# A change to a kernel

A Trainium2 kernel in raw Bass. Each change is traced through the code before it is run; then its result is given, and at the end why.

## The inputs

From the reference program:

~~~python
D_MODEL = 1024
BATCH = 1
SEQ = 512
DEPTH = 1
N_META = 16
GRID_W = 64
NA_WIN_ROWS = 8
NA_WIN_COLS = 16
NA_HEADS = 8
NA_HEAD_DIM = 64
NA_WIDTH = NA_HEADS * NA_HEAD_DIM
GLA_HEADS = 4
GLA_DK = 64
GLA_DV = 128
GLA_KW = GLA_HEADS * GLA_DK
GLA_VW = GLA_HEADS * GLA_DV
GLA_GATE_RANK = 16
GLA_GATE_TAU = 16.0
GLA_CHUNK = 64
MIX_WIDTH = NA_WIDTH + GLA_VW
IN_COLS = 3 * NA_WIDTH + 2 * GLA_KW + 2 * GLA_VW + 2 * GLA_GATE_RANK
D_FF = 2816
CONV_W = 3
RMS_EPS = 1e-6
HEAD_DIM = 64
ATTN_Q_HEADS = D_MODEL // (2 * HEAD_DIM)
ATTN_KV_HEADS = ATTN_Q_HEADS // 4
ATTN_GROUP = ATTN_Q_HEADS // ATTN_KV_HEADS
ATTN_WIDTH = ATTN_Q_HEADS * HEAD_DIM
KV_WIDTH = ATTN_KV_HEADS * HEAD_DIM
WINDOW = 128
BLOCK = 128
ROPE_THETA = 500000.0
ROT_DIM = HEAD_DIM // 4
RWKV_HEADS = D_MODEL // (2 * HEAD_DIM)
RWKV_WIDTH = RWKV_HEADS * HEAD_DIM
DECAY_RANK = 64
ICLR_RANK = 64
GATE_RANK = 128
N_BRANCH = 2
D_FF_2 = 4 * D_MODEL
PLE_DIM = 256
NORM_EPS = 1e-6
GN_EPS = 64e-5
O_Q = 0
def setup_inputs(seed=0):
    out = dict(first_inputs(seed))
    for name, value in second_inputs(seed + 1).items():
        if name != "x":
            out[name + "_2"] = value
    return out
def setup_inputs(seed=0):
    import zlib
    import numpy as np
    out = dict(_drawn_inputs(seed))
    spreads = {}
    factors = {'ffn_conv_b': 3.225,
     'norm_mix_2': 3.439,
     'q_norm_2': 8.0,
     'k_norm_2': 8.0,
     'sink_2': 8.0,
     'w2_2': 6.412,
     'k_k_2': 38.4,
     'k_a_2': 4.629,
     'lnx_w_2': 43.816,
     'lnx_b_2': 64.0,
     'norm_ple_2': 200.0,
     'norm_ffn_2': 8.0,
     'p_2': 6.623,
     'w_ple_gate_2': 8.0,
     'w_ple_2': 6.61}
    for name, (base, spread) in spreads.items():
        noise = np.random.default_rng([zlib.crc32(name.encode()), seed]).standard_normal(out[name].shape)
        drawn = base * np.exp(spread * noise) if base else spread * noise
        out[name] = __import__('jax').numpy.asarray(drawn.astype(out[name].dtype))
    for name, factor in factors.items():
        out[name] = (out[name] * factor).astype(out[name].dtype)
    return out
~~~

## The kernel

This version passes the check below. Parts that the changes do not touch are left out, as marked.

~~~python
import numpy as np
import concourse.bass as bass
from concourse import mybir
from contextlib import ExitStack
F32 = mybir.dt.float32
F32R = mybir.dt.float32r
U8 = mybir.dt.uint8
ALU = mybir.AluOpType
ACT = mybir.ActivationFunctionType
X = mybir.AxisListType.X
P = 128
D = 1024
KT = D // P
META = 16
GRID = 512
L = META + GRID
HALF = L // 2
NEAR = GRID + 2
SLOT = 256
EPS = 1e-6
NA_H, NA_D = 8, 64
# ... lines 22 to 63 left out
def shape_constants():
# ... lines 65 to 97 left out
    for k in range(LEVELS):
        block = (p >> (k + 1)) == (f >> (k + 1))
# ... lines 100 to 105 left out
class Phase:
    def __init__(self, n0, c0, count, tiles, before):
        self.n0, self.c0, self.count, self.tiles, self.before = n0, c0, count, tiles, before
# ... lines 109 to 111 left out
    def end(self):
        return self.done(self.count - 1)
# ... lines 114 to 117 left out
class Ring:
    def __init__(self, ctx, nc, tag):
        def sem(name):
            return nc.alloc_semaphore(f"{tag}_{name}")
        def sb(name, dt):
            return ctx.enter_context(nc.sbuf_tensor(f"{tag}_{name}", [P, 2, KT * SLOT], dt))
        self.raw, self.hi, self.lo = sb("w_raw", F32), sb("w_hi", F32R), sb("w_lo", F32R)
# ... lines 125 to 127 left out
        self.tile_done = sem("tile_done")
        self.tile_free = sem("tile_free")
        self.phases = []
    def phase(self, count, tiles=2):
        before = self.phases[-1] if self.phases else None
# ... lines 133 to 137 left out
def each_slot(eng, ph, body):
    def peeled(j):
        body(j, (ph.n0 + j) // 2, (ph.n0 + j) % 2)
    head = 2 + ph.n0 % 2
# ... lines 142 to 153 left out
def load_phase(sp, R, ph, src, size=KT * SLOT):
# ... lines 155 to 159 left out
def hi_slot(act, nc, R, q, r, free, size=KT * SLOT):
# ... lines 161 to 168 left out
def lo_slot(dve, nc, R, q, r, size=KT * SLOT):
# ... lines 170 to 177 left out
    nc.tensor.matmul(out, w_hi, u_hi, start=start, stop=False)
    nc.tensor.matmul(out, w_lo, u_hi, start=False, stop=False)
    return nc.tensor.matmul(out, w_hi, u_lo, start=False, stop=stop)
# ... lines 181 to 190 left out
def gemm_slot(pe, nc, R, ph, j, q, r, u_hi, u_lo, outs, rows=range(KT), cols=SLOT, ready=None, then=None):
    pe.wait_ge(R.split, 2 * q + r + 1)
    for m in range(ph.tiles):
# ... lines 194 to 199 left out
        for part, (out, tok) in enumerate(outs[place]):
# ... lines 201 to 206 left out
        last.then_inc(R.tile_done, 1)
        if then:
            then(m)
def norm_square(act, nc, x, sq, free, squared, tokens, loaded):
    for k in range(KT):
# ... lines 212 to 215 left out
        nc.scalar.activation(sq[:, k % 2, 0:tokens], x[:, k, :], ACT.Square).then_inc(squared, 1)
# ... lines 217 to 219 left out
        for out, tok in outs:
            last = nc.tensor.matmul(out, ones, sq[:, k % 2, tok], start=k == 0, stop=k == KT - 1)
        last.then_inc(summed, 1)
def add_squares(pool, nc, sq, total, squared, added, n=0, count=KT - 1):
    for k in range(count):
        pool.wait_ge(squared, KT * n + k + 1)
        if k:
            pool.wait_ge(added, count * n + k)
            nc.gpsimd.tensor_tensor(total, total, sq[:, k % 2, :], ALU.add).then_inc(added, 1)
# ... lines 229 to 232 left out
        last = nc.tensor.matmul(out[0:n, j:j + 1], sq[:, n * j:n * j + n], C("ones")[:, 0:1], start=start and j == 0, stop=stop and j == groups - 1)
    return last
def spread_tokens(pe, nc, C, outs, diag, n, groups):
    for j in range(groups):
        out = outs[j * len(outs) // groups]
        c0 = n * (j % (groups // len(outs)))
        last = nc.tensor.matmul(out[:, c0:c0 + n], C("ones")[0:n, :], diag[0:n, j, :], start=True, stop=True)
# ... lines 240 to 243 left out
def ahead_hi(act, nc, R, n, free):
    if n < slots_in(R):
        hi_slot(act, nc, R, n // 2, n % 2, free)
# ... lines 247 to 253 stand in the diff
        def sb(name, shape, dt=F32):
            return ctx.enter_context(nc.sbuf_tensor(f"m_{name}", shape, dt))
        def gain(name, k=0):
            at = PARAMS[name][0] + k
# ... lines 258 to 264 stand in the diff
        tmp = sb("tmp", [P, 2, 512])
        at = sb("at", [P, 2, 2, 2, P])
# ... lines 267 to 269 left out
        sm = sb("sm", [META, 8, META])
        pm = sb("pm", [META, P])
        st = sb("st", [P, 96])
        bank = ctx.enter_context(nc.psum_tensor("m_bank", [P, 8, 512], F32))
        bias_rows = nc.dram_tensor("bias_rows", (P, NA_H, 3 * P), F32).ap()
        v_rows = nc.dram_tensor("v_rows", (GRID, 512), F32).ap()
        eye = C("ident")
# ... lines 277 to 279 left out
        sq = flat[:, 0:2 * L].rearrange("p (a b) -> p a b", a=2)
        unit, rs = flat[:, 2 * L:3 * L], flat[:, 3 * L:4 * L]
# ... lines 282 to 285 left out
        inner_bias = work
        edge_bias = state_flat[:, 0:2 * NA_H * (2 * P + META)].rearrange("p (a b c) -> p a b c", a=2, b=NA_H)
# ... lines 288 to 299 stand in the diff
        size = [P] * 4 + [META]
        tok = [slice(META + P * t, META + P * t + P) for t in range(4)] + [slice(0, META)]
        chunks = [[(0, 1 + 2 * t), (1, 2 + 2 * t)] for t in range(4)] + [[(0, 0)]]
        rows = lambda half, n: slice(64 * half, 64 * half + min(n, CH))
        LA = lambda t: vg[0:size[t], t, 0:512]
        NEGATIVE = lambda t: acc[0:size[t], 4 + t if t < 4 else 0, 0:512]
        V = lambda t, rr, h0, h1: vg[rr, t, 512 + h0 * P:512 + h1 * P]
        QD = lambda hp, i, tk: h[hp, i, tk]
        QK = 8
        halves = [slice(0, HALF), slice(HALF, L)]
# ... lines 310 to 312 left out
        quarters = lambda a: a.rearrange("p (a b) -> p a b", a=4)
# ... lines 314 to 321 left out
        oi_done, oi_read, ds_done, ds_read, scan = (sem(x) for x in ("oi_done", "oi_read", "ds_done", "ds_read", "scan"))
        in_done, o_sum, osq, osq_sum = (sem(x) for x in ("in_done", "o_sum", "osq", "osq_sum"))
        g_std, g_rs, on2, ot2, mix_hi2, mix_lo2 = (sem(x) for x in ("g_std", "g_rs", "on2", "ot2", "mix_hi2", "mix_lo2"))
# ... lines 325 to 330 left out
        ms_done, ms, mp_done, mt_done, mt_copied, mo_done, mo_read = (
            sem(x) for x in ("ms_done", "ms", "mp_done", "mt_done", "mt_copied", "mo_done", "mo_read"))
        ss_done, na_std, na_rs, diag_done, ot_done, mix_hi, mix_lo = (
            sem(x) for x in ("ss_done", "na_std", "na_rs", "diag_done", "ot_done", "mix_hi", "mix_lo"))
# ... lines 335 to 341 left out
        points += [(("scan", 0), 70)] + [(("states", t), 10) for t in range(5)] + [(("norm", 0), 50)]
        points += [(("masks", hh), 12) for hh in range(NA_H)]
        points += [(("last", 0), sum(length) - sum(count for _, count in points))]
# ... lines 345 to 348 left out
            finished[name] = sum(1 for g in range(TILES) if sum(length[0:g + 1]) <= total)
        def slot_at(g):
# ... lines 351 to 361 stand in the diff
            nc.vector.tensor_reduce(ssq[0:n, t, :], tmp[0:n, t % 2, :].rearrange("p (a b) -> p a b", a=4), X, ALU.add).then_inc(osq_sum, 1)
        def out_bank(t):
            return bank[:, 2 + t if t < 4 else 1, :].rearrange("p (a b) -> p a b", a=4)[:, :, 0:size[t]]
        def gbuf(t):
            return acc[:, 0:4, META + P * t:META + P * t + P]
# ... lines 367 to 379 left out
        def _(sp):
# ... lines 381 to 394 left out
            for j in range(2):
                load_rows(wo_gla.n0 + j, j, 4)
                sp.wait_ge(R.tile_free, tm_na.c0 + 5 * j + 4)
                f = slice(256 * j, 256 * j + 256)
                sp.dma_start(v_rows.rearrange("(t p) n -> p t n", p=P)[:, :, f], vg[:, 0:4, f]).then_inc(v_out, 16)
                sp.wait_ge(v_out, 16 * (j + 1))
                for r in range(NA_ROWS):
                    src = v_rows[64 * r:64 * r + 64, f].rearrange("(c w) n -> w c n", c=4)
                    sp.dma_start(near_v[WIN * r:WIN * r + WIN, :, f], src).then_inc(v_turned, 16)
# ... lines 404 to 409 stand in the diff
            rp = io["rpb"]
            for hh in range(NA_H):
                for a in range(NA_ROWS):
                    src = bass.AP(tensor=rp.tensor, offset=(hh * RPB_R + a) * PAD_C + 2 * WIN,
# ... lines 414 to 416 left out
            pool.wait_ge(bias_spread, 16 * NA_ROWS * NA_H)
# ... lines 418 to 423 left out
        def _(pe):
# ... lines 425 to 429 left out
            for k in range(KT):
                pe.wait_ge(u_done, k + 1)
                for r, c0, n, b in first_tiles:
# ... lines 433 to 436 left out
                    if k == KT - 1:
                        last.then_inc(R.tile_done, 1)
            pe.wait_ge(R.split, fm_gla.n0 + 2)
            for m in range(2):
# ... lines 441 to 447 left out
                last.then_inc(R.tile_done, 1)
            def token_tile(out, r, t):
                n, tk = size[t], tok[t]
                for k in range(KT):
# ... lines 452 to 457 left out
                    if k == KT - 1:
                        last.then_inc(R.tile_done, 1)
# ... lines 460 to 553 left out
            pe.wait_ge(scan, 28)
# ... lines 555 to 572 left out
            pe.wait_ge(R.tile_free, fm_na.end())
# ... lines 574 to 579 left out
            pe.wait_ge(ms, 1)
            pe.wait_ge(o_sum, 10)
            for t in range(5):
                n = size[t]
                pe.wait_ge(on2, t + 1)
                for f in range(4):
                    last = nc.tensor.transpose(out_bank(t)[:, f, :], V(t, slice(0, n), f, f + 1), eye[0:n, 0:n])
                last.then_inc(ot2, 1)
            pe.wait_ge(bias_loaded, 16)
# ... lines 589 to 594 stand in the diff
            def half_products():
                for g in range(KT):
                    n, m = wo_gla.n0 + g // 4, g % 4
                    r = n % 2
                    if m == 0:
# ... lines 600 to 614 stand in the diff
                                yield
            half_gemm = half_products()
            def run_half(count):
                for _ in range(count):
                    next(half_gemm)
            def scores(i):
                c, hh = divmod(i, NA_H)
# ... lines 622 to 624 left out
                else:
                    pe.wait_ge(mix_lo2, 3 + i)
# ... lines 627 to 631 left out
                else:
                    nc.tensor.matmul(bank[:, b, META:META + P * count], q, acc[hp, 4 + hh // 2, META + P * first:META + P * (first + count)],
                                     start=True, stop=True)
                    last = nc.tensor.matmul(bank[:, b, 0:META], q, acc[hp, 4 + hh // 2, 0:META], start=True, stop=True)
                last.then_inc(s_done, 1)
            def turn(i):
                count = near(i // NA_H)[1]
                pe.wait_ge(p_done, i + 1)
                if i >= 2:
                    pe.wait_ge(pt_copied, i - 1)
                    pe.wait_ge(o_read, i - 1)
# ... lines 643 to 648 stand in the diff
                nc.tensor.transpose(bank[0:META, b + 1, 0:P], s[:, i % 2, 0:META], eye).then_inc(t_done, 1)
            def values(i):
                c, hh = divmod(i, NA_H)
# ... lines 652 to 660 left out
                                     start=k == 0, stop=False)
                nc.tensor.matmul(bank[:, b, P:2 * P], ptm[:, i % 2, :], vg[:, 4, cols],
# ... lines 663 to 696 stand in the diff
            for g in range(KT):
                n, m = wo_na.n0 + g // 4, g % 4
# ... lines 699 to 703 left out
                else:
                    pe.wait_ge(R.tile_free, wo_gla.end())
# ... lines 706 to 711 left out
                last.then_inc(R.tile_done, 1)
        @block.scalar
        def _(act):
            act.dma_start(C.all[:], io["consts"]).then_inc(const_loaded, 16)
            act.dma_start(PV[:], io["params"]).then_inc(const_loaded, 16)
# ... lines 717 to 719 left out
            nc.scalar.activation(narrow(R.hi[:, 0, :]), narrow(R.raw[:, 0, :]), ACT.Copy).then_inc(R.hi_done, 1)
# ... lines 721 to 727 left out
            act.wait_ge(R.tile_done, zz.end())
# ... lines 729 to 731 left out
            for j in range(2):
                for m in range(2):
                    act.wait_ge(R.tile_done, fm_gla.c0 + 2 * j + m + 1)
# ... lines 735 to 739 left out
            for j in range(4):
                for t in range(5):
                    act.wait_ge(R.tile_done, tm_gla.c0 + 5 * j + t + 1)
# ... lines 743 to 748 left out
                if j == 1:
                    for t in range(5):
                        act.wait_ge(ab, t + 1)
                        nc.scalar.activation(LA(t), LA(t), ACT.Exp, scale=-1.0).then_inc(la_exp, 1)
# ... lines 753 to 757 left out
            def evacuate(name, skip=()):
                while taken[0] < finished[name]:
                    g = taken[0]
                    n, m = slot_at(g)
                    act.wait_ge(R.tile_done, fm_na.c0 + g + 1)
# ... lines 763 to 774 left out
            for t in range(5):
# ... lines 776 to 780 left out
                nc.scalar.activation(e_pos[:, :, 0:n], src, ACT.Exp, scale=1.0 / 16).then_inc(e_done, 1)
                nc.scalar.activation(e_neg[:, :, 0:n], src, ACT.Exp, scale=-1.0 / 16).then_inc(e_done, 1)
# ... lines 783 to 786 left out
                nc.scalar.activation(tmp[0:n, t % 2, :], vg[0:n, t, 1024:1536], ACT.Exp, scale=-1.0).then_inc(sg_exp, 1)
# ... lines 788 to 793 left out
            evacuate(("scan", 0))
            for t in range(5):
# ... lines 796 to 798 left out
                if t >= 2:
                    act.wait_ge(osq_sum, t - 1)
# ... lines 801 to 819 stand in the diff
                act.wait_ge(r_done, i + 1)
                b = 2 * (i % 2) + 1
                c0 = 64 * (hh % 2)
                nc.scalar.activation(gbuf(t)[:, hh // 2, c0:c0 + 64], bank[:, b, P + c0:P + c0 + 64], ACT.Copy,
# ... lines 824 to 829 left out
            def keep_part(g):
                act.wait_ge(R.tile_done, wo_gla.c0 + g + 1)
                nc.scalar.activation(part(g).rearrange("p (a b) -> p a b", a=2), bank[:, 6:8, 0:HALF], ACT.Copy).then_inc(R.tile_free, 1)
            def square_group(t):
                if t:
                    act.wait_ge(ss_done, t)
                act.wait_ge(o_read, NA_H * (t + 1))
                nc.scalar.activation(quarters(scratch), gbuf(t), ACT.Square, accum_out=ss[:, t:t + 1]).then_inc(ss_done, 1)
            def hi_piece(n, k, free):
                if k == 0:
                    act.wait_ge(R.loaded[n % 2], 16 * (n // 2) + 16)
                    act.wait_ge(R.tile_done, free)
                c = slice(512 * k, 512 * k + 512)
                last = nc.scalar.activation(R.hi[:, n % 2, c], R.raw[:, n % 2, c], ACT.Copy)
                if k == 3:
                    last.then_inc(R.hi_done, 1)
            for i in range(NI):
                n = P * near(i // NA_H)[1] + META
                act.wait_ge(mx_done, i + 1)
                nc.scalar.activation(s[:, i % 2, 0:n], s[:, i % 2, 0:n], ACT.Exp, bias=nm[:, i % 2:i % 2 + 1],
                                     accum_out=den[:, i:i + 1]).then_inc(p_done, 1)
                if kept_after(i - 1) is not None:
                    keep_part(kept_after(i - 1))
                if i >= 1:
# ... lines 854 to 879 stand in the diff
                    nc.scalar.activation(mixed_of(u_hi, f, t), turned_of(t, f), ACT.Copy,
                                         scale=gain("na_gain", f)).then_inc(mix_hi, 1)
            ahead_hi(act, nc, R, wo_na.n0 + 1, wo_gla.end())
            for t in range(KT):
# ... lines 884 to 886 left out
                nc.scalar.activation(psq[:, t % 2, :], acc[:, t, :], ACT.Square).then_inc(p_squared, 1)
                if t == 4:
                    ahead_hi(act, nc, R, wo_na.n0 + 2, wo_na.c0 + 4)
        @block.vector
        def _(dve):
            nc.vector.memset(vg[:, 4, 0:512], 0.0).then_inc(cleared, 1)
# ... lines 893 to 896 left out
            nc.vector.tensor_tensor(narrow(R.lo[:, 0, :]), narrow(R.raw[:, 0, :]), narrow(R.hi[:, 0, :]).bitcast(F32),
                                    ALU.subtract).then_inc(R.split, 1)
# ... lines 899 to 901 left out
            for k in range(KT + 1):
# ... lines 903 to 909 left out
                if k:
                    dve.wait_ge(u_hi_done, k)
                    nc.vector.tensor_tensor(u_lo[:, k - 1, :], sq[:, (k - 1) % 2, :], u_hi[:, k - 1, :].bitcast(F32),
                                            ALU.subtract).then_inc(u_done, 1)
            nc.vector.memset(gla_in[32:33, 4, :], 1.0).then_inc(ones_row, 1)
# ... lines 915 to 917 left out
            for j in range(4):
# ... lines 919 to 922 left out
                if j == 2:
                    for t in range(5):
                        dve.wait_ge(la_log, t + 1)
                        dve.wait_ge(below, t + 1)
                        nc.vector.tensor_tensor(LA(t), NEGATIVE(t), LA(t), ALU.subtract).then_inc(la_done, 1)
            taken = [0]
            def split_more(name):
                while taken[0] < finished[name]:
                    g = taken[0]
                    if last_of_slot(g) and g < TILES - 1:
                        ahead_lo(dve, nc, R, slot_at(g)[0] + 2)
                    taken[0] += 1
            def silu(t):
                n = size[t]
                dve.wait_ge(sg_exp, t + 1)
                nc.vector.tensor_scalar(tmp[0:n, t % 2, :], tmp[0:n, t % 2, :], 1.0, None, ALU.add).then_inc(sg, 1)
# ... lines 939 to 943 left out
            for t in range(5):
# ... lines 945 to 949 left out
                for d in range(2):
# ... lines 951 to 953 left out
                    nc.vector.tensor_tensor(k_inv[:, i, 0:n], gla_in[:, 2:4, tok[t]], e_neg[:, i, 0:n], ALU.mult).then_inc(qk, 1)
# ... lines 955 to 969 left out
                    nc.vector.tensor_copy(state[:, :, :, c, :].rearrange("p a b v -> p (a b) v"),
                                          bank[:, half, :].rearrange("p (a v) -> p a v", a=4)).then_inc(ds_read, 1)
# ... lines 972 to 978 stand in the diff
                for d in range(2):
                    c = step if d == 0 else NCH - step
                    front = c - 1 if d == 0 else c + 1
                    for fi in range(2):
                        if step > 1:
# ... lines 984 to 989 stand in the diff
                dve.wait_ge(oi_read, t + 1)
                for par in range(2):
                    o = V(t, slice(0, n), 0, 4).rearrange("p (a b c) -> p a b c", a=2, b=2)[:, :, par, :]
                    src = bank[0:n, 2 + 2 * (t % 2) + par, 0:256].rearrange("p (a c) -> p a c", a=2)
                    nc.vector.tensor_tensor(o, src, o, ALU.add).then_inc(o_sum, 1)
                split_more(("states", t))
# ... lines 996 to 999 left out
            for par in range(2):
                last = nc.vector.tensor_scalar(sm[:, par:8:2, :], bank[0:META, par, 0:64].rearrange("p (a b) -> p a b", a=4), 0.125, None, ALU.mult)
            last.then_inc(ms, 1)
            dve.wait_ge(ms, 1)
            nc.vector.tensor_reduce(mmx, sm[:], X, ALU.max).then_inc(ms, 1)
            dve.wait_ge(ms, 2)
            nc.vector.tensor_tensor(sm[:], sm[:], mmx.unsqueeze(2).broadcast_to([META, 8, META]), ALU.subtract).then_inc(ms, 1)
# ... lines 1007 to 1014 stand in the diff
                for hh in range(4):
                    last = nc.vector.scalar_tensor_tensor(V(t, slice(0, n), hh, hh + 1), V(t, slice(0, n), hh, hh + 1),
# ... lines 1017 to 1022 stand in the diff
            nc.vector.tensor_tensor(sm[:], sm[:], mmx.unsqueeze(2).broadcast_to([META, 8, META]), ALU.mult).then_inc(ms, 1)
            split_more(("norm", 0))
# ... lines 1025 to 1027 left out
            for hh in range(NA_H):
                dve.wait_ge(flipped, hh + 1)
                for dst, u0, w0, count in ((edge_bias[:, 0, hh, META:], 1, 3, 2), (edge_bias[:, 1, hh, META:], 0, 5, 2),
                                           (inner_bias[:, hh, META:], 0, 0, 3)):
                    src = bank[:, 0, 0:3 * P].rearrange("p (r g w) -> p g r w", r=NA_ROWS, g=3)[:, u0:u0 + count]
                    mask = C("near")[:, WIN * w0:WIN * (w0 + count)].rearrange("p (g w) -> p g w", g=count)
# ... lines 1034 to 1045 stand in the diff
                dve.wait_ge(t_done, i + 1)
                if i >= 2:
                    dve.wait_ge(o_done, i - 1)
                n = P * near(i // NA_H)[1]
                nc.vector.tensor_copy(pt[:, i % 2, 0:n], bank[:, 2 * (i % 2), 0:n]).then_inc(pt_copied, 1)
            def lo_piece(n, k):
                if k == 0:
                    dve.wait_ge(R.hi_done, n + 1)
                c = slice(512 * k, 512 * k + 512)
                last = nc.vector.tensor_tensor(R.lo[:, n % 2, c], R.raw[:, n % 2, c], R.hi[:, n % 2, c].bitcast(F32), ALU.subtract)
                if k == 3:
                    last.then_inc(R.split, 1)
            dve.wait_ge(no_bias, 2)
            dve.wait_ge(masked, NA_H)
            for i in range(NI):
                c, hh = divmod(i, NA_H)
# ... lines 1062 to 1065 left out
                nc.vector.scalar_tensor_tensor(s[:, i % 2, 0:n], bank[:, 4 + i % 2, 0:n], 0.125, bias_of(c, hh),
                                               ALU.mult, ALU.add).then_inc(s_read, 1)
                dve.wait_ge(s_read, i + 1)
# ... lines 1069 to 1076 stand in the diff
            dve.wait_ge(na_std, 2)
            nc.vector.reciprocal(nrs[:, 0:4], nrs[:, 0:4]).then_inc(na_rs, 1)
            nc.vector.reciprocal(nrs[0:META, 4:5], nrs[0:META, 4:5]).then_inc(na_rs, 1)
            dve.wait_ge(na_rs, 2)
            for t in range(5):
                n = size[t]
                nc.vector.tensor_scalar(diag[0:n, t, 0:n], eye[0:n, 0:n], nrs[0:n, t:t + 1], None, ALU.mult).then_inc(diag_done, 1)
# ... lines 1084 to 1090 left out
            for t in range(KT):
                dve.wait_ge(R.tile_done, wo_na.c0 + t + 1)
                b = (6, 2)[t % 2]
                nc.vector.tensor_tensor(acc[:, t, :].rearrange("p (a b) -> p a b", a=2), bank[:, b:b + 2, 0:HALF],
                                        part(t).rearrange("p (a b) -> p a b", a=2), ALU.add).then_inc(R.tile_free, 1)
# ... lines 1096 to 1098 left out
def ffn_block(nc, io, C, PV, h, rms, block, R, into, out, groups, u_hi, u_lo, acc, before):
    with ExitStack() as ctx:
        def sem(name):
            return nc.alloc_semaphore(f"f_{name}")
        def sb(name, shape, dt=F32):
            return ctx.enter_context(nc.sbuf_tensor(f"f_{name}", shape, dt))
# ... lines 1105 to 1115 left out
        bank = ctx.enter_context(nc.psum_tensor("f_bank", [P, 8, 512], F32))
# ... lines 1117 to 1120 left out
        part = NEAR // 2
        halves = [slice(L - NEAR - 1, L - part), slice(L - part - 1, L)]
# ... lines 1123 to 1135 left out
        def _(sp):
# ... lines 1137 to 1140 left out
        def _(pool):
            add_squares(pool, nc, sq, sq_sum, psquared, sq_added)
        @block.tensor
        def _(pe):
# ... lines 1145 to 1187 left out
        def _(act):
# ... lines 1189 to 1239 left out
        def _(dve):
# ... lines 1241 to 1299 left out
def attention_block(nc, io, C, PV, h, zr, attn_t, rw_t, q_t, shift, small, c2, recurrent, gate_pre, rms, block, R, qkv, mixed, gates,
                    u_hi, u_lo, acc, cleared, before):
    with ExitStack() as ctx:
        def sem(name):
            return nc.alloc_semaphore(f"a_{name}")
        def sb(name, shape, dt=F32):
            return ctx.enter_context(nc.sbuf_tensor(f"a_{name}", shape, dt))
        def gain(name, k=0):
            at = PARAMS[name][0] + k
            return PV[:, at:at + 1]
        x = h[:, :, META:L]
        u_hi, u_lo = u_hi[:, :, 0:GRID], u_lo[:, :, 0:GRID]
        tmp = acc[:, :, 0:GRID]
        stage = rw_t[:, 1:4, :]
        tok = sb("qkv", [P, NB, 768])
# ... lines 1315 to 1321 left out
        st = sb("st", [P, 160])
        nm, den, rden = st[:, 0:2], st[:, 2:34], st[:, 34:66]
        hs = st[:, 66:106].rearrange("p (a b) -> p a b", a=NB)
        bank = ctx.enter_context(nc.psum_tensor("a_bank", [P, 8, 512], F32))
# ... lines 1326 to 1372 left out
        def _(sp):
# ... lines 1374 to 1389 left out
        def _(pool):
# ... lines 1391 to 1400 left out
        def _(pe):
# ... lines 1402 to 1554 left out
        def _(act):
# ... lines 1556 to 1649 left out
            for i in range(NI):
# ... lines 1651 to 1661 left out
                nc.scalar.activation(s[:, i % 2, c0:], s[:, i % 2, c0:], ACT.Exp, bias=nm[:, i % 2:i % 2 + 1],
                                     accum_out=den[:, i:i + 1]).then_inc(p_done, 1)
# ... lines 1664 to 1672 left out
        def _(dve):
# ... lines 1674 to 1828 left out
        self.parts = (first, second)
# ... lines 1830 to 1846 left out
        self.sg, self.rate, self.cum, self.before, self.e_neg, self.kdir = (row(k) for k in range(6))
# ... lines 1848 to 1860 left out
def rwkv_block(nc, io, C, PV, w, block, before):
    with ExitStack() as ctx:
        sem = w.sem.get
        def sb(name, shape, dt=F32):
            return ctx.enter_context(nc.sbuf_tensor(f"r_{name}", shape, dt))
# ... lines 1866 to 1888 left out
        bank = ctx.enter_context(nc.psum_tensor("r_bank", [P, 8, 512], F32))
# ... lines 1890 to 1927 left out
        def _(sp):
# ... lines 1929 to 1931 left out
        def _(pe):
# ... lines 1933 to 2141 left out
        def _(act):
# ... lines 2143 to 2227 left out
        def _(dve):
# ... lines 2229 to 2401 left out
def merge_block(nc, io, C, PV, h, attn_t, rw_t, gate_pre):
    with ExitStack() as ctx:
        def sem(name):
            return nc.alloc_semaphore(f"g_{name}")
        def sb(name, shape, dt=F32):
            return ctx.enter_context(nc.sbuf_tensor(f"g_{name}", shape, dt))
        def gain(name, k=0):
            at = PARAMS[name][0] + k
            return PV[:, at:at + 1]
        R = Ring(ctx, nc, "g")
# ... lines 2412 to 2415 left out
        for _ in range(GROUPS):
# ... lines 2417 to 2421 left out
        u_hi, u_lo = sb("u_hi", [P, KT, GRID], F32R), sb("u_lo", [P, KT, GRID], F32R)
# ... lines 2423 to 2431 left out
        bank = ctx.enter_context(nc.psum_tensor("g_bank", [P, 8, 512], F32))
# ... lines 2433 to 2445 left out
        block = ctx.enter_context(nc.Block())
        @block.sync
        def _(sp):
# ... lines 2449 to 2468 left out
        def _(pool):
# ... lines 2470 to 2474 left out
        def _(pe):
# ... lines 2476 to 2506 left out
        def _(act):
# ... lines 2508 to 2568 left out
        def _(dve):
# ... lines 2570 to 2611 left out
            nc.vector.tensor_tensor(p_lo[:], p_raw[:], p_hi[:].bitcast(F32), ALU.subtract).then_inc(p_done, 1)
            add_to_x(out, 1)
            for g in range(GROUPS):
                def relu_slot(j, q, r, g=g):
# ... lines 2616 to 2619 left out
                    for m in range(2):
                        t = 2 * j + m
                        a = branch[:, 4 + t % 4, :]
                        dve.wait_ge(R.tile_done, ff1[g].c0 + t + 1)
# ... lines 2624 to 2630 left out
                        nc.vector.tensor_tensor(u_lo[:, t, :], branch[:, 12 + t % 4, :], u_hi[:, t, :].bitcast(F32),
                                                ALU.subtract).then_inc(relu_done, 1)
                each_slot(dve, ff1[g], relu_slot)
                dve.wait_ge(R.tile_free, ff1[g].end())
                add_to_x(ff2[g], 2 if g == GROUPS - 1 else None)
            def ple_slot(j, q, r):
                lo_next(dve, nc, R, ple, j, q, r)
                for t in range(KT):
                    dve.wait_ge(R.tile_done, ple.c0 + t + 1)
# ... lines 2640 to 2643 left out
            def pgate_slot(j, q, r):
                lo_next(dve, nc, R, pgate, j, q, r)
                for m in range(2):
                    t = 2 * j + m
                    dve.wait_ge(R.tile_done, pgate.c0 + t + 1)
# ... lines 2649 to 2652 left out
                    nc.vector.tensor_tensor(x[:, t, :], branch[:, t, :], x[:, t, :], ALU.add).then_inc(x_done, 1)
# ... lines 2654 to 2658 left out
        at, n = CONSTS[name]
        return self.all[:, at:at + n]
def two_layers(nc, io):
# ... lines 2662 to 2667 stand in the diff
        late = ExitStack()
        before = nc.snapshot_sems()
        right = lambda n, shape, dt=F32: late.enter_context(nc.sbuf_tensor(n, shape, dt, side="right"))
        with ExitStack() as all_stages:
            acc = late.enter_context(nc.sbuf_tensor("acc", [P, KT, L], F32))
            block = all_stages.enter_context(nc.Block())
            with ExitStack() as shared:
                R = Ring(shared, nc, "w")
                mixer = [R.phase(count, tiles) for count, tiles in ((1, 1), (2, 2), (4, 5), (4, 2), (2, 5), (2, 4), (2, 4))]
                groups = [(0, 9), (9, 8), (17, 5)]
                into, out = [], []
                for _, count in groups:
                    into.append(R.phase(count))
                    out.append(R.phase(4))
                qkv, mixed, gates = R.phase(3, 4), R.phase(7), R.phase(8)
# ... lines 2683 to 2689 stand in the diff
                zr = right("zr", [P, 14, GRID])
                q_t, shift = right("q_t", [P, 4, GRID]), right("shift", [P, 2, GRID + 2])
                small, c2 = right("small", [P, 10 * HD]), right("consts2", [P, N_CONSTS2])
                levels, masks = right("levels", [P, 2, LEVELS, NB * CH // 2], U8), right("masks", [P, len(CHUNK_MASKS), CH])
                def recurrent():
                    @block.gpsimd
                    def _(pool):
                        pool.wait_ge(R.tile_done, mixed.c0 + 2)
# ... lines 2698 to 2767 left out
    arrays, io = {}, {}
    for name, value in pack(inputs).items():
        arrays[f"in_{name}"] = value
        io[name] = nc.dram_tensor(f"in_{name}", value.shape, _mybir.dt.from_np(value.dtype), kind="ExternalInput").ap()
# ... lines 2772 to 2776 left out
~~~

## The check

Each version is built for the chip and then run in the instruction-level simulator with its race detector on. The run must end, and the outputs must be finite and agree with the reference within bounds. A version can fail by a data race, a semaphore race, a deadlock, NaN or inf, wrong values, a read of memory that it has not written, or a refusal by the build. The simulator fills memory that was never written with NaN and refuses most reads of bytes that still belong to an earlier tile. The race detector takes semaphore waits and drains, with what follows from them, as order. Queue order serves between TensorE's matmuls and transposes, except in the row-tile case below; on another engine it does not order a compute instruction's write after an earlier compute instruction's read, whatever the distance. It also counts as data races, when nothing orders them, two engines on one PSUM bank and 32-partition quadrant, reads included; two matmuls from different row tiles of one tiling mode into one bank and quadrant; and two Pool instructions in which different Q7 cores both read or both write the same 16 partitions, the cores being counted from each operand's start partition. A wait on an engine's compute instruction covers its earlier compute instructions. Most reads of SBUF or PSUM bytes last written under another tensor's name are refused, padding included.

## Change 1, to the kernel above

~~~diff
--- before.py
+++ after.py
@@ -247,7 +247,7 @@
 def ahead_lo(dve, nc, R, n):
     if n < slots_in(R):
         lo_slot(dve, nc, R, n // 2, n % 2)
-def mixer_block(nc, io, C, PV, h, block, R, phases, u_hi, u_lo, acc):
+def mixer_block(nc, io, C, PV, h, h_place, block, R, phases, u_hi, u_lo, acc):
     with ExitStack() as ctx:
         def sem(name):
             return nc.alloc_semaphore(f"m_{name}")
@@ -258,7 +258,11 @@
             return PV[:, at:at + 1]
         zz, fm_gla, tm_gla, fm_na, tm_na, wo_gla, wo_na = phases
         NCK = 1 + NCH
+        gla_place = -(-nc.sbuf_base // 32) * 32
         gla_in = sb("gla_in", [P, 5, L])
+        spare = sb("spare", [P, 2, L])
+        mix_hi_u = nc.alloc_sbuf_tensor_at("m_mix_hi", [P, 4, L], F32R, offset=h_place)
+        mix_lo_u = nc.alloc_sbuf_tensor_at("m_mix_lo", [P, 4, L], F32R, offset=gla_place)
         vg = sb("vg", [P, 5, 1536])
         work = sb("work", [P, NA_H, 3 * P + META])
         state = sb("state", [P, 2, 2, NCK, GLA_DV])
@@ -288,12 +292,13 @@
         diag = state_flat[:, 0:5 * P].rearrange("p (a b) -> p a b", a=5)
         s = at_flat[:, 0:2 * ROW].rearrange("p (a b) -> p a b", a=2)
         pt = tmp[:].rearrange("p a b -> p (a b)")[:, 0:6 * P].rearrange("p (a b) -> p a b", a=2)
-        om = gla_in[0:META, 4, 0:512]
+        om = vg[0:META, 0:4, 1040:1040 + P]
         near_v = h[:, 4:8, 0:512]
-        scratch = vg[:, 4, 1024:1536]
-        part = lambda m: vg[:, m, 512:512 + L] if m < 4 else gla_in[:, m - 4, :]
+        scratch = gla_in[:, 4, 0:512]
+        parts = [vg[:, m, 512:512 + L] for m in range(4)] + [spare[:, 0, :], spare[:, 1, :], vg[:, 4, 512:512 + L], gla_in[:, 4, :]]
+        part = lambda m: parts[m]
         nm, den, rden = st[:, 0:2], st[:, 2:34], st[:, 34:66]
-        ss, nrs = st[:, 66:71], st[:, 71:76]
+        ss, nrs, warm = st[:, 66:71], st[:, 71:76], st[:, 92:93]
         mmx, msum = st[0:META, 76:84], st[0:META, 84:92]
         psq = vg[:, 0:2, 0:L]
         sq_sum = vg[:, 4, 0:L]
@@ -351,11 +356,13 @@
             return (fm_na.n0 + g // 2, g % 2) if g < FM else (tm_na.n0 + (g - FM) // 5, (g - FM) % 5)
         def last_of_slot(g):
             return g % 2 == 1 if g < FM else (g - FM) % 5 == 4
-        FIRST = 7
-        per_step = lambda i: ((0, 3, 3), (3, 3, 3), (3, 3, 3))[(i - FIRST) % 3] if FIRST <= i < FIRST + 24 else (0, 0, 0)
+        opening_steps = [(3, 6, 3), (2, 2, 2), (2, 2, 2)]
+        steady = [(0, 0, 6), (2, 2, 2), (2, 2, 2), (2, 2, 2)]
+        closing = [(0, 0, 2)] * 3 + [(0, 2, 2), (0, 0, 2)]
+        per_step = opening_steps + 6 * steady + closing
         def kept_after(i):
-            return (i - FIRST) // 3 if FIRST <= i < FIRST + 24 and (i - FIRST) % 3 == 2 else None
-        HI_AT, LO_AT = FIRST + 12, FIRST + 17
+            return i // 4 if i % 4 == 2 and i < 27 else None
+        HI_AT, LO_AT = 15, 20
         def sum_heads(dve, t):
             n = size[t]
             dve.wait_ge(osq, t + 1)
@@ -404,6 +411,7 @@
             for j in range(2):
                 load_rows(wo_na.n0 + j, j, 0)
             sp.wait_ge(o_done, NI)
+            sp.wait_ge(R.tile_done, wo_gla.end())
             sp.dma_start(h[:], io["h"]).then_inc(h_back, 16)
         @block.gpsimd
         def _(pool):
@@ -589,6 +597,13 @@
             for hh in range(NA_H):
                 if hh:
                     pe.wait_ge(masked, hh)
+                if hh == 6:
+                    pe.wait_ge(ms, 6)
+                    pe.wait_ge(mix_lo2, 5)
+                    for head in range(NA_H):
+                        last = nc.tensor.transpose(bank[0:META, 1, head * META:head * META + META], sm[:, head, :],
+                                                   eye[0:META, 0:META])
+                    last.then_inc(mt_done, 1)
                 nc.tensor.matmul(bank[:, 0, 0:3 * P], C("flip"), inner_bias[:, hh, META:ROW], start=True, stop=True).then_inc(flipped, 1)
                 run(("masks", hh))
             run(("last", 0))
@@ -600,15 +615,13 @@
                         pe.wait_ge(R.split, n + 1)
                     if g == 0:
                         pe.wait_ge(mix_lo2, 5)
-                        pe.wait_ge(mo_read, 1)
-                    else:
-                        pe.wait_ge(R.tile_free, wo_gla.c0 + g)
+                    pe.wait_ge(R.tile_free, wo_gla.c0 + g)
                     for k in range(4):
                         c0 = 1024 * (m // 2) + k * SLOT + (m % 2) * P
-                        for left, right in ((R.hi, u_hi), (R.lo, u_hi), (R.hi, u_lo)):
-                            start, stop = k == 0 and left is R.hi and right is u_hi, k == 3 and right is u_lo
+                        for left, right in ((R.hi, mix_hi_u), (R.lo, mix_hi_u), (R.hi, mix_lo_u)):
+                            start, stop = k == 0 and left is R.hi and right is mix_hi_u, k == 3 and right is mix_lo_u
                             for i in range(2):
-                                last = nc.tensor.matmul(bank[:, 6 + i, 0:HALF], left[:, r, c0:c0 + P], right[:, 4 + k, halves[i]],
+                                last = nc.tensor.matmul(bank[:, 6 + i, 0:HALF], left[:, r, c0:c0 + P], right[:, k, halves[i]],
                                                         start=start, stop=stop)
                                 if stop and i == 1:
                                     last.then_inc(R.tile_done, 1)
@@ -643,6 +656,8 @@
                 else:
                     pe.wait_ge(masked, NA_H)
                     pe.wait_ge(mix_lo2, 5)
+                if i == 1:
+                    pe.wait_ge(mo_read, 1)
                 b = 2 * (i % 2)
                 for k in range(count):
                     nc.tensor.transpose(bank[:, b, k * P:k * P + P], s[:, i % 2, META + k * P:META + k * P + P], eye)
@@ -663,34 +678,31 @@
                                  start=False, stop=True).then_inc(o_done, 1)
             scores(0)
             for i in range(NI):
-                run_half(per_step(i)[0])
+                run_half(per_step[i][0])
                 if i + 1 < NI:
                     scores(i + 1)
-                run_half(per_step(i)[1])
+                if i == 0:
+                    pe.wait_ge(mt_copied, 1)
+                    pe.wait_ge(R.tile_free, tm_na.end())
+                    for hh in range(NA_H):
+                        last = nc.tensor.matmul(bank[0:META, 3, hh * 64:hh * 64 + 64], pm[:, hh * META:hh * META + META],
+                                                vg[0:META, 4, hh * 64:hh * 64 + 64], start=True, stop=True)
+                    last.then_inc(mo_done, 1)
+                run_half(per_step[i][1])
                 turn(i)
-                run_half(per_step(i)[2])
+                run_half(per_step[i][2])
                 if i >= 1:
                     values(i - 1)
-                if i == 2:
-                    pe.wait_ge(ms, 6)
-                    pe.wait_ge(R.tile_free, tm_na.end())
-                    for hh in range(NA_H):
-                        last = nc.tensor.transpose(bank[0:META, 6, hh * META:hh * META + META], sm[:, hh, :], eye[0:META, 0:META])
-                    last.then_inc(mt_done, 1)
-                if i == 4:
-                    pe.wait_ge(mt_copied, 1)
-                    for hh in range(NA_H):
-                        last = nc.tensor.matmul(bank[0:META, 7, hh * 64:hh * 64 + 64], pm[:, hh * META:hh * META + META],
-                                                vg[0:META, 4, hh * 64:hh * 64 + 64], start=True, stop=True)
-                    last.then_inc(mo_done, 1)
             values(NI - 1)
+            for _ in half_gemm:
+                pass
             pe.wait_ge(o_read, NI)
             pe.wait_ge(s_read, NI)
             pe.wait_ge(diag_done, 5)
             for t in range(5):
                 n = size[t]
                 for f in range(4):
-                    left = gbuf(t)[:, f, :] if t < 4 else om[:, f * P:f * P + P]
+                    left = gbuf(t)[:, f, :] if t < 4 else om[:, f, :]
                     last = nc.tensor.matmul(bank[:, t, f * P:f * P + n], left, diag[0:n, t, 0:n], start=True, stop=True)
                 last.then_inc(ot_done, 1)
             pe.wait_ge(mix_lo, 5)
@@ -801,19 +813,21 @@
                 else:
                     act.wait_ge(sg_done, 5)
                 nc.scalar.activation(tmp[0:n, t % 2, :], V(t, slice(0, n), 0, 4), ACT.Square).then_inc(osq, 1)
-            act.wait_ge(ms, 3)
-            nc.scalar.activation(sm[:], sm[:], ACT.Exp).then_inc(mp_done, 1)
             act.wait_ge(osq_sum, 5)
             for nn, tt in ((P, slice(0, 4)), (META, slice(4, 5))):
                 nc.scalar.activation(ssq[0:nn, tt, :], ssq[0:nn, tt, :], ACT.Sqrt, scale=1.0 / GLA_DV, bias=EPS).then_inc(g_std, 1)
+            act.wait_ge(ms, 3)
+            nc.scalar.activation(sm[:], sm[:], ACT.Exp).then_inc(mp_done, 1)
             evacuate(("norm", 0))
             for hh in range(NA_H):
+                if hh < 5:
+                    act.wait_ge(ot2, hh + 1)
+                    nc.scalar.activation(mix_hi_u[:, :, tok[hh]], out_bank(hh), ACT.Copy, scale=gain("gla_gain")).then_inc(mix_hi2, 1)
                 evacuate(("masks", hh))
+                if hh == 6:
+                    act.wait_ge(mt_done, 1)
+                    nc.scalar.activation(pm[:], bank[0:META, 1, 0:P], ACT.Copy).then_inc(mt_copied, 1)
             evacuate(("last", 0))
-            for t in range(5):
-                act.wait_ge(ot2, t + 1)
-                nc.scalar.activation(u_hi[:, 4:8, tok[t]], out_bank(t), ACT.Copy, scale=gain("gla_gain")).then_inc(mix_hi2, 1)
-            ahead_hi(act, nc, R, wo_gla.n0 + 1, tm_na.end())
             def read_o(i):
                 t, hh = divmod(i, NA_H)
                 act.wait_ge(o_done, i + 1)
@@ -854,26 +868,27 @@
                     copy_ptm(i - 1)
                 if i >= 2:
                     read_o(i - 2)
-                if i == 4:
-                    act.wait_ge(mt_done, 1)
-                    nc.scalar.activation(pm[:], bank[0:META, 6, 0:P], ACT.Copy).then_inc(mt_copied, 1)
-                if i == 6:
+                if i == 0:
                     act.wait_ge(mo_done, 1)
-                    nc.scalar.activation(om, bank[0:META, 7, :], ACT.Copy).then_inc(mo_read, 1)
+                    nc.scalar.activation(om, quarters(bank[0:META, 3, :]), ACT.Copy).then_inc(mo_read, 1)
+                if 1 <= i <= 4:
+                    hi_piece(wo_gla.n0 + 1, i - 1, tm_na.end())
                 if i % NA_H == 2 and i > NA_H:
                     square_group(i // NA_H - 1)
                 if HI_AT < i <= HI_AT + 4:
                     hi_piece(wo_na.n0, i - HI_AT - 1, wo_gla.c0 + 4)
             copy_ptm(NI - 1)
+            nc.scalar.activation(warm, C("ones")[:, 0:1], ACT.Sqrt)
             read_o(NI - 2)
             read_o(NI - 1)
             square_group(NB - 1)
             act.wait_ge(ss_done, NB)
             act.wait_ge(mo_read, 1)
-            nc.scalar.activation(scratch[0:META], om, ACT.Square, accum_out=ss[0:META, 4:5]).then_inc(ss_done, 1)
+            nc.scalar.activation(quarters(scratch[0:META]), om, ACT.Square, accum_out=ss[0:META, 4:5]).then_inc(ss_done, 1)
             act.wait_ge(ss_done, NB + 1)
             nc.scalar.activation(nrs[:, 0:4], ss[:, 0:4], ACT.Sqrt, scale=1.0 / 512, bias=EPS).then_inc(na_std, 1)
             nc.scalar.activation(nrs[0:META, 4:5], ss[0:META, 4:5], ACT.Sqrt, scale=1.0 / 512, bias=EPS).then_inc(na_std, 1)
+            keep_part(KT - 1)
             for t in range(5):
                 act.wait_ge(ot_done, t + 1)
                 for f in range(4):
@@ -972,7 +987,6 @@
                 split_more(("scores", t))
                 silu(t)
                 split_more(("outputs", t))
-            split_more(("scan", 0))
             dve.wait_ge(ds_read, NCK)
             dve.wait_ge(qk, QK * 5)
             for step in range(1, NCH):
@@ -984,6 +998,7 @@
                             dve.wait_ge(scan, 4 * (step - 1))
                         nc.vector.scalar_tensor_tensor(state[:, d, fi, c, :], state[:, d, fi, front, :], decay[:, d, fi, c:c + 1],
                                                        state[:, d, fi, c, :], ALU.mult, ALU.add).then_inc(scan, 1)
+            split_more(("scan", 0))
             for t in range(5):
                 n = size[t]
                 dve.wait_ge(in_done, t + 1)
@@ -1007,8 +1022,6 @@
             dve.wait_ge(g_std, 2)
             for nn, tt in ((P, slice(0, 4)), (META, slice(4, 5))):
                 nc.vector.reciprocal(ssq[0:nn, tt, :], ssq[0:nn, tt, :]).then_inc(g_rs, 1)
-            dve.wait_ge(mp_done, 1)
-            nc.vector.tensor_reduce(msum, sm[:], X, ALU.add).then_inc(ms, 1)
             dve.wait_ge(g_rs, 2)
             for t in range(5):
                 n = size[t]
@@ -1017,6 +1030,8 @@
                                                           ssq[0:n, t, hh:hh + 1], vg[0:n, t, 1024 + hh * P:1024 + hh * P + P],
                                                           ALU.mult, ALU.mult)
                 last.then_inc(on2, 1)
+            dve.wait_ge(mp_done, 1)
+            nc.vector.tensor_reduce(msum, sm[:], X, ALU.add).then_inc(ms, 1)
             dve.wait_ge(ms, 4)
             nc.vector.reciprocal(mmx, msum).then_inc(ms, 1)
             dve.wait_ge(ms, 5)
@@ -1034,12 +1049,12 @@
                     last = nc.vector.tensor_tensor(dst[:, 0:P * count].rearrange("p (g r w) -> p g r w", g=count, r=NA_ROWS), src,
                                                    mask.unsqueeze(2).broadcast_to([P, count, NA_ROWS, WIN]), ALU.add)
                 last.then_inc(masked, 1)
+                if hh < 5:
+                    dve.wait_ge(mix_hi2, hh + 1)
+                    nc.vector.scalar_tensor_tensor(mix_lo_u[:, :, tok[hh]], out_bank(hh), gain("gla_gain"),
+                                                   mix_hi_u[:, :, tok[hh]].bitcast(F32), ALU.mult, ALU.subtract).then_inc(mix_lo2, 1)
                 split_more(("masks", hh))
             split_more(("last", 0))
-            for t in range(5):
-                dve.wait_ge(mix_hi2, t + 1)
-                nc.vector.scalar_tensor_tensor(u_lo[:, 4:8, tok[t]], out_bank(t), gain("gla_gain"),
-                                               u_hi[:, 4:8, tok[t]].bitcast(F32), ALU.mult, ALU.subtract).then_inc(mix_lo2, 1)
             def copy_pt(i):
                 dve.wait_ge(p_done, i + 1)
                 nc.vector.reciprocal(rden[:, i:i + 1], den[:, i:i + 1]).then_inc(r_done, 1)
@@ -1069,8 +1084,8 @@
                 nc.vector.tensor_reduce(nm[:, i % 2:i % 2 + 1], s[:, i % 2, 0:n], X, ALU.max, negate=True).then_inc(mx_done, 1)
                 if i >= 1:
                     copy_pt(i - 1)
-                if i == 1:
-                    ahead_lo(dve, nc, R, wo_gla.n0 + 1)
+                if 5 <= i <= 8:
+                    lo_piece(wo_gla.n0 + 1, i - 5)
                 if LO_AT < i <= LO_AT + 4:
                     lo_piece(wo_na.n0, i - LO_AT - 1)
             copy_pt(NI - 1)
@@ -2662,6 +2677,7 @@
     with ExitStack() as ctx:
         C = Consts(ctx.enter_context(nc.sbuf_tensor("consts", [P, N_CONSTS], F32)))
         PV = ctx.enter_context(nc.sbuf_tensor("params", [P, N_PARAMS], F32))
+        h_place = -(-nc.sbuf_base // 32) * 32
         h = ctx.enter_context(nc.sbuf_tensor("h", [P, KT, L], F32))
         rms = ctx.enter_context(nc.sbuf_tensor("rms", [P, L], F32))
         gate_pre = nc.dram_tensor("gate_pre", (P, 2 * KT, GRID), F32).ap()
@@ -2683,7 +2699,7 @@
                 u_hi, u_lo = (shared.enter_context(nc.sbuf_tensor(n, [P, KT, L], F32R)) for n in ("u_hi", "u_lo"))
                 cleared = nc.alloc_semaphore("cleared")
                 first = nc.snapshot_sems()
-                after_mixer = mixer_block(nc, io, C, PV, h, block, R, mixer, u_hi, u_lo, acc)
+                after_mixer = mixer_block(nc, io, C, PV, h, h_place, block, R, mixer, u_hi, u_lo, acc)
                 after_ffn = ffn_block(nc, io, C, PV, h, rms, block, R, into, out, groups, u_hi, u_lo, acc, after_mixer)
                 spent = nc.allocated_since(first)
                 attn_t, rw_t = (ctx.enter_context(nc.sbuf_tensor(n, [P, 4, GRID], F32, side="right")) for n in ("attn_t", "rw_t"))
~~~

### Trace

1. The hunks in order.
 - `mixer_block` takes `h_place`. `spare` [P,2,L] is new. `m_mix_hi` lies on h rows 0-3 and `m_mix_lo` on gla_in rows 0-3.
 - `om` moves to vg[0:16, 0:4, 1040:1168], `scratch` to gla_in row 4, parts 4-7 to spare 0, spare 1, vg[:,4,512:1040] and gla_in row 4. `warm` is st column 92.
 - `per_step`, `kept_after`, `HI_AT` and `LO_AT` are rescheduled. `h_back` gains a wait on tile_done.
 - PE: the meta transposes go to bank 1 at hh 6, the meta product to bank 3 at i 0. Turn 1 waits for mo_read. The half gemm reads the new buffers and is drained after `values(NI-1)`.
 - ACT: sqrt goes before the sm exp; the GLA mix copies join the mask loop; pm, om, hi pieces and `keep_part(7)` move; the `warm` activation is added.
 - DVE: split_more("scan"), the msum reduction, mix_lo and lo pieces move.
 - `two_layers`: `h_place` is computed and passed.

2. Gemm count. One g issues 4 × 3 × 2 = 24 matmuls, and the old table gave 6+9+9 = 24 per g. New: opening 12+6+6 = 24 covers g 0 at i 0-2. Steady is 6+6+6+6 = 24, six times, for g 1-6 at i 3-26. Closing is 2+2+2+4+2 = 12, and the table has 3+24+5 = 32 entries. The missing 12 matmuls of g 7 come from `for _ in half_gemm`. `kept_after` gives 0 at i 2, 1 at i 6, and 6 at i 26, each on the iteration in which its g ends.

3. Can g 1 hang at i 3? Its `R.tile_free, wo_gla.c0 + 1` is met after turn(3). ACT supplies it at its iteration 3, after Exp(3), which needs only scores(3), issued at PE i 2. `keep_part(0)` needs g 0, also finished at i 2. g 7 starts after turn(27); `keep_part(6)` sits at ACT i 27 and g 6 ended at i 26. The chain advances. The last `keep_part(7)` waits for g 7, drained before PE waits on `diag_done`. No cycle.

4. Mask loop. At hh 6 PE waits `ms` 6 and `mix_lo2` 5. DVE raises mix_lo2 to 5 at hh 4, needing flipped 5 and mix_hi2 5. ACT gets there needing ot2 5 and the tiles of masks 0-3, all issued before hh 6. ms reaches 6 before DVE's mask loop. Its msum step waits mp_done, and ACT now runs g_std first; g_std needs only osq_sum 5, which precedes in DVE's code. ACT's wait for mt_done follows evacuate(masks 6), whose tiles PE issues in the same trip. This closes.

5. Banks of the meta path. Bank 1 held out_bank(4); its last reader is DVE's fifth mix_lo, covered by `mix_lo2, 5` before the transposes. Bank 3 held out_bank(1), covered by the same wait. pm is copied from bank 1, and `mt_copied` precedes turn(0), which writes bank 1. The meta product in bank 3 is read by ACT at i 0, and turn(1), the next writer of bank 3, waits `mo_read, 1`. mo_done is issued before turn(0), so ACT's wait after Exp(0) is met. No bank conflict found.

6. Ring pieces. The hi pieces of wo_gla.n0+1 run at ACT i 1-4 and the lo pieces at DVE i 5-8, before g 4 starts at i 15. Those of wo_na.n0 run at i 16-19 after tile_done c0+4 (g 3 ended at i 14), and lo at 21-24. Each slot's first lo_piece waits hi_done. Closed.

7. Overlays. m_mix_hi covers h rows 0-3 and near_v is rows 4-7, so the bytes are disjoint. QD readers are the GLA products, whose results fed on2 and then ot2, which ACT awaits. `h_back` now waits wo_gla.end, covering the last PE read of m_mix_hi. m_mix_lo covers gla_in rows 0-3; row 4 is kept under gla_in's name. The padded placement depends on the builder, whose rule is not printed; the round-up to 32 bytes is consistent for both.

8. Parts 0-3 are vg columns 512:1040 of rows 0-3 and om starts at 1040, so they abut without overlap. `scratch` and part 7 share gla_in row 4. ACT waits ss_done NB+1 before the sqrt pair and keep_part(7), so the squares have completed. `warm` touches only column 92, after msum's 84:92. The new `spare` adds 4224 bytes per partition; the total cannot be formed.

9. Part 6 is vg[:,4,512:1040]. Which other names cover row 4? The unchanged `sq_sum = vg[:, 4, 0:L]` has L = 528, so it covers columns 0:528. The overlap is columns 512:528, the first 16 elements (the meta tokens) of part 6. Formerly row 4 held no part at all; parts 4-7 were in gla_in.

10. When are the two live? Part 6 is written by `keep_part(6)` at ACT i 27 and read by DVE in the final loop at t 6: `part(t)...ALU.add`. In that loop ACT squares acc rows into `psq` and raises `p_squared` at each t. `add_squares` is the printed helper that lets Pool accumulate such a ring into `total`: it waits `squared >= k+1` and writes total, for k up to 6. The mixer's call to it is in left-out lines; `sq_sum` beside `psq`, and the same pairing printed in ffn_block (`sq, sq_sum, psquared, sq_added`), place it there. The opening norm has its own `sq`, with PE sums per k, so it does not account for sq_sum.

11. Trip by trip. k 1 writes sq_sum after p_squared 2, that is after DVE t 1. k 5 writes it after p_squared 6, after DVE t 5. k 6 needs p_squared 7, after DVE t 6. DVE t 6 waits only `R.tile_done, wo_na.c0 + 7`, from PE, whose printed waits follow tile_free. The psq ring may hold ACT back for Pool, but no printed wait leads from Pool's k 5 add to the DVE read. So that write and the read of columns 512:528 are on two engines with no order between them. Pool's earlier writes also destroy the kept meta values before t 6.

12. Does psq have the same trouble? It covers columns 0:528 of rows 0 and 1, overlapping parts 0 and 1. psq row 0 is first written after DVE t 0 has read part 0, and row 1 after DVE t 1 has read part 1. That order closes; for row 4 nothing similar holds, because part 6 is read late while sq_sum starts early.

13. Weighing. Schedule, banks, ring and overlays close. The fault is part 6 sharing 16 columns with sq_sum. It corrupts the meta columns of output tile 6, and the Pool write against the DVE read is unordered, so the race detector should report it before values are compared. The forecast is a data race, with wrong values behind it; the left-out Pool call is the remaining uncertainty.

Verdict before the run: it fails with a data race (chance of passing: 10 in 100).

### Result

The version failed with a data race.

~~~text
RaceCondition: Single-core race (core 0)
READ(m_vg) without proper synchronization with prior op WRITE(m_vg) which is Pool instruction #75, but this READ is only synchronized with Pool instructions through #73.
Prior Instruction I-200 :  PL TensorTensor wait:S[m_sq_added]>=4 out=[dt.float32@m_vg_set+6144:[[7680, 128], [1, 528]]] in=[dt.float32@m_vg_set+6144:[[7680, 128], [1, 528]], dt.float32@m_vg_set:[[7680, 128], [1, 528]]] op=AluOpType.add  update:S[m_sq_added]++1
Current Instruction I-4316 : DVE TensorTensor wait:S[w_tile_done]>=58 out=[dt.float32@acc_set+3168:[[4224, 128], [1, 528]]] in=[dt.float32@m_bank_set+3072:[[4096, 128], [512, 2], [1, 264]], dt.float32@m_vg_set+6656:[[7680, 128], [1, 528]]] op=AluOpType.add  update:S[w_tile_free]++1
~~~

## Trying a fix

Steps 9 to 11 found it. The Pool add, `m_sq_added` at 4 (k 4, where step 11 took k 5), writes `m_vg` 6144 to 6671; DVE at t 6 reads part 6 from 6656, ordered only through Pool #73. Part 6 must start past `sq_sum`, at column 528.

~~~diff
--- before.py
+++ after.py
@@ -296,5 +296,5 @@
         near_v = h[:, 4:8, 0:512]
         scratch = gla_in[:, 4, 0:512]
-        parts = [vg[:, m, 512:512 + L] for m in range(4)] + [spare[:, 0, :], spare[:, 1, :], vg[:, 4, 512:512 + L], gla_in[:, 4, :]]
+        parts = [vg[:, m, 512:512 + L] for m in range(4)] + [spare[:, 0, :], spare[:, 1, :], vg[:, 4, L:2 * L], gla_in[:, 4, :]]
         part = lambda m: parts[m]
         nm, den, rden = st[:, 0:2], st[:, 2:34], st[:, 34:66]
~~~

Part 6 becomes columns 528:1056 of row 4, disjoint from `sq_sum` at 0:528 and the meta values at 0:512. `om` uses rows 0 to 3 only. The added columns 1040:1056 held gate values, last read for `on2`, which leads through `ot2` to ACT before `keep_part(6)`. No space is added. Parts 0 and 1 still overlap `psq`, but are read before it is written. A left-out user of row 4 or a later hidden fault remains possible; passing is likely. Chance of passing: 87 in 100.

The patched version passed the check.

The run confirms that moving part 6 to column 528 removes the race in the simulator; the patched version was not run on a chip. It cures the fault, adds no wait and gives up nothing of the change. The forecast that parts 0 and 1 are read before `psq` is written rests on ACT waits in left-out lines; the pass supports it.

## Why change 1 failed

The rule is the check's: accesses by two engines to the same bytes, one of them a write, need an order. Before the change parts 4 to 7 lay in `gla_in[:, m - 4, :]`, so `sq_sum` shared no bytes with a part. A chip would be harmed as well: Pool adds ordered before the read already overwrite the kept values (not run), and the overview of the Trainium skill calls unsynced concurrent access to the same memory a real hazard.

The trace in hindsight. Steps 9 to 11 decided the case, by tying the early Pool accumulation to the late DVE read. Step 11 argued from the k = 5 add, where the detector reported k = 4; k = 5 comes later on Pool, so it too lies past #73, where the order ends. Step 10 rested on the mixer's left-out call to `add_squares`, which the message bears out. Step 12 rested on ACT waits that are left out. The pass of the patched version supports the closings of steps 2 to 8 and 12 in the simulator, including the space that step 8 left open and the placement in step 7. The wrong values forecast behind the race were not shown, because the run stopped at the race.

To carry over. When a kept result moves into a shared buffer, list every alias of that row with its column range and lifetime; a slice starting at 512 overlaps an alias that starts at column 0 and is L = 528 wide. An overlap is safe only where the old value's last read is ordered before the new write, as step 12 argues for parts 0 and 1.
